# A change to a kernel

A Trainium2 kernel in raw Bass. Each change is traced through the code before it is run; then its result is given, and at the end why.

## The inputs

From the reference program:

~~~python
D_MODEL = 1024
BATCH = 1
SEQ = 512
DEPTH = 2
N_MIXERS = 2
RMS_EPS = 1e-6
LN_EPS = 1e-5
CHUNK = 128
A_WIDTH = 2 * D_MODEL
A_GROUPS = 8
A_GROUP_DIM = A_WIDTH // A_GROUPS
B_WIDTH = 3 * D_MODEL // 2
B_HEADS = 12
B_HEAD_DIM = B_WIDTH // B_HEADS
CONV_WIDTH = 4
RG_C = 8.0
N_A_LAYERS = (DEPTH + 1) // 2
N_B_LAYERS = DEPTH // 2
DEPTH_2 = 1
N_MEM = 256
EPS = 1e-6
FOX_HEADS = 8
FOX_HEAD_DIM = 64
FOX_WIDTH = FOX_HEADS * FOX_HEAD_DIM
Q_BLOCK = 128
GDN_HEADS = 4
GDN_HEAD_DIM = 128
GDN_WIDTH = GDN_HEADS * GDN_HEAD_DIM
CHUNK_2 = 64
MIX_WIDTH = FOX_WIDTH + GDN_WIDTH
IN_PROJ_SIZES = (FOX_WIDTH, FOX_WIDTH, FOX_WIDTH, FOX_HEADS,
                 GDN_WIDTH, GDN_WIDTH, GDN_WIDTH, GDN_WIDTH, GDN_HEADS, GDN_HEADS)
IN_PROJ_WIDTH = sum(IN_PROJ_SIZES)
SPLIT_POINTS = tuple(np.cumsum(IN_PROJ_SIZES)[:-1].tolist())
MEM_HEADS = 4
MEM_HEAD_DIM = D_MODEL // MEM_HEADS
D_FF = 2816
FFN_RESIDUAL_WEIGHT = 0.5
_drawn_inputs = setup_inputs
def setup_inputs(seed=0):
    out = dict(first_inputs(seed))
    for name, value in second_inputs(seed + 1).items():
        if name != "x":
            out[name + "_2"] = value
    return out
def setup_inputs(seed=0):
    import zlib
    import numpy as np
    out = dict(_drawn_inputs(seed))
    spreads = {}
    factors = {'a_ln_w': 3.056,
     'a_ln_b': 7.842,
     'b_gate_a_b': 8.0,
     'b_gate_x_b': 8.0,
     'ffn1_pre_norm_2': 3.209,
     'ffn1_post_norm_2': 4.552,
     'gdn_out_norm_2': 5.106,
     'mix_post_norm_2': 4.205,
     'mem_pre_norm_2': 4.91,
     'mem_kv_norm_2': 3.409,
     'mem_post_norm_2': 17.773,
     'ffn2_pre_norm_2': 87.209,
     'ffn2_post_norm_2': 158.943}
    for name, (base, spread) in spreads.items():
        noise = np.random.default_rng([zlib.crc32(name.encode()), seed]).standard_normal(out[name].shape)
        drawn = base * np.exp(spread * noise) if base else spread * noise
        out[name] = __import__('jax').numpy.asarray(drawn.astype(out[name].dtype))
    for name, factor in factors.items():
        out[name] = (out[name] * factor).astype(out[name].dtype)
    return out
~~~

## The kernel

This version passes the check below. Parts that the changes do not touch are left out, as marked.

~~~python
from contextlib import ExitStack
import numpy as np
import concourse.bass as bass
from concourse import mybir
F32 = mybir.dt.float32
F32R = mybir.dt.float32r
I32 = mybir.dt.int32
ALU = mybir.AluOpType
ACT = mybir.ActivationFunctionType
AX = mybir.AxisListType
P = 128
SEQ = 512
# ... lines 13 to 22 left out
FOXH, FOXD = 8, 64
GH, GD = 4, 128
CH = 64
# ... lines 26 to 32 left out
SLOT = (0, 6, 12, 17)
RMAX = 22
# ... lines 35 to 45 left out
    _at += _n
NVEC = _at
class Phase:
    def __init__(self, name, rounds, tiles):
        self.name, self.rounds, self.tiles = name, rounds, tiles
        self.units = UNITS[tiles]
        self.base = 0
    def used(self, r, j):
        return 4 * (self.base + r) + j + 1
PHASES = [
    Phase("a_v", 8, 16), Phase("a_ug", 16, 16), Phase("a_out", 8, 16),
    Phase("b_in", 12, 16), Phase("b_out", 8, 12),
    Phase("ffn1_up", 22, 16), Phase("ffn1_down", 8, 22),
    Phase("mem_k", 4, 16), Phase("fox_v", 2, 16), Phase("small", 2, 4), Phase("fox_qk", 4, 16),
    Phase("gdn_qkv", 6, 16), Phase("gdn_z", 2, 16), Phase("mix_out", 4, 16), Phase("mem_v", 4, 16), Phase("mem_q", 4, 16), Phase("mem_o", 4, 16),
    Phase("ffn2_up", 22, 16), Phase("ffn2_down", 8, 22),
]
PH = {ph.name: ph for ph in PHASES}
def number(phases):
    base = 0
    for ph in phases:
# ... lines 67 to 79 stand in the diff
                body(pair * 2 + parity, parity, pair)
# ... lines 81 to 86 stand in the diff
        eng.sem_inc(passed, 1)
def _members(kind, *parts):
    return [(f"{name}_{kind}", n) for name, n in parts]
STATS = ("s0", 1), ("s1", 1), ("s2", 1), ("s2b", 1), ("m", 1), ("f1", 1), ("s3", 1), ("mx", 1), ("s4", 1), ("mo", 1), ("s5", 1), ("f2", 1)
SPLITS = ("s0", KD), ("s1", KD), ("s2", KD), ("m", KD), ("s3", KD), ("m2", KD), ("s4", KD), ("s5", KD)
SQUARES = ("s0", KD), ("s1", KD), ("s2", 2 * KD), ("m", KD), ("s3", KD), ("s4", KD), ("s5", KD)
BRANCHES = ("f1", KD), ("mx", KD), ("mo", KD), ("f2", KD)
FFNS = ("a", KA), ("ffn1", KF), ("ffn2", KF)
SHARED = [
    _members("sum", *(s for s in STATS if s[0] != "s2b")), _members("diag", *STATS), _members("rows", *STATS), _members("rb", *STATS),
    _members("hi", *SPLITS), _members("lo", *SPLITS), _members("sq", *SQUARES), _members("added", *SQUARES),
    *(_members(kind, *BRANCHES) for kind in ("f", "sq", "added")),
    _members("x", ("f1", KD), ("mx", KD), ("mo", KD - 3), ("f2", KD - 3)),
    *(_members(kind, *FFNS) for kind in ("tg", "tu", "y", "yh", "yl")),
    _members("sg", *FFNS[1:]), _members("neg", ("lam", 1), ("rows", 1)), _members("exp", ("lam", 1), ("rows", 1)),
    *(_members(kind, ("gl", 2 * GH), ("go", GH)) for kind in ("sq", "sums", "diags", "spread", "scaled")),
    *([(f"b_{b}", n * KB), (f"g_{g}", n * 3 * GH)] for b, g, n in (("xb", "xb", 1), ("xc0", "c0", 1), ("taps", "taps", 2), ("xc", "conv", 1))),
    *(_members(kind, ("fx", FOXH * TOK), ("ma", MH * TOK)) for kind in ("s", "nm", "e", "p", "t", "pt")),
    [("causal", 2), ("masks", 28)], [("b_thg", KB), ("g_th", 4 * GH)], [("b_sg", KB), ("fx_r", FOXH * TOK)],
    [("raw_first0", 16), ("mem_in", 32)], [("raw_first1", 16), ("stored", 16 * KD)],
# ... lines 107 to 121 left out
    def due(self, name, value):
        return self(name), value + self.start.get(name, 0)
class Chain:
    def __init__(self, eng, sem):
        self.eng, self.sem, self.at, self.n = eng, sem, 0, 0
    def __call__(self, instruction):
        instruction.then_inc(self.sem, 1)
        self.at = self.at + 1
        self.n += 1
        self.eng.wait_ge(self.sem, self.at)
def first(r):
    return isinstance(r, int) and r == 0
def build(nc, dram, out, phases=PHASES, dump=None):
# ... lines 135 to 137 left out
    with ctx:
        base = 16640
        def place(name, at_kib, shape, dt=F32):
            return nc.alloc_sbuf_tensor_at(name, [P] + shape, dt, offset=base + int(at_kib * KIB))
# ... lines 142 to 146 left out
        RAW = place("raw_weights", 144, [2, RMAX, P])
        WH = place("weights_hi", 166, [RMAX, P], F32R)
# ... lines 149 to 157 left out
        def vec(name, k=0):
            return V_[:, bass.ds(VEC[name] + k, 1)] if not isinstance(k, int) else V_[:, VEC[name] + k:VEC[name] + k + 1]
        PS = [ctx.enter_context(nc.psum_tensor(f"bank{i}", [P, SEQ], F32))[:, :] for i in range(8)]
        S = Sems(nc, ctx)
        due = S.due
        units_ready, units_used = S("units_ready"), S("units_used")
        def wait(eng, sem, value):
            wait_alone(eng, sem, value, S("scalar_passed") if eng is nc.scalar else S("gpsimd_passed"))
# ... lines 166 to 177 left out
        B_XB = place("b_xb", YAT + 62, [2, SEQ + 8])
        B_XC = place("b_xc", YAT + 66.5, [2, SEQ])
        B_TG = place("b_tg", YAT + 70.5, [2, SEQ])
        B_TMP = place("b_temps", YAT + 74.5, [10, SEQ])
        Y_H = place("ffn_y_hi", YAT, [KF, SEQ], F32R)
        Y_L = place("ffn_y_lo", YAT + 44, [KF, SEQ], F32R)
        def sp_loads(sp):
            for ph in phases:
                src = dram[ph.name]
                def body(r, parity, pair, ph=ph, src=src):
                    if isinstance(r, int) and ph.base + r == 0:
                        at = 0
                        for j, n in enumerate(ph.units):
                            sp.dma_start(RAW[:, 0, at:at + n, :].rearrange("p t n -> p (t n)"), src[0][:, at * P:(at + n) * P]).then_inc(S(f"raw_first{j}"), 16)
                            at += n
                        return
                    if not (isinstance(r, int) and ph.base + r < 2):
                        sp.wait_ge(units_ready, 4 * (ph.base - 1) + 4 * r)
                    sp.dma_start(RAW[:, parity, 0:ph.tiles, :].rearrange("p t n -> p (t n)"), src[r]).then_inc(S(f"raw{parity}"), 16)
                rounds(sp, ph, body)
        def split_unit(pool, ph, r, j, parity):
# ... lines 199 to 209 stand in the diff
            for ph in phases:
                if ph.name == "gdn_qkv":
                    pool_fox(pool)
                if ph.name in ("gdn_qkv", "gdn_z"):
                    continue
                after_first = None
                if ph.name == "a_ug":
                    pool_causal_w_s(pool)
                elif ph.name == "fox_qk":
                    pool_causal_mask(pool)
                elif ph.name == "mix_out":
                    pool_fox_lo(pool)
                    pool_levels(pool)
                    pool_gates(pool)
                elif ph.name == "ffn2_up":
                    after_first = lambda: pool_residuals(pool, "mo", "mem_post", 1.0, F2)
                def body(r, parity, pair, ph=ph, after_first=after_first):
                    very_first = isinstance(r, int) and ph.base + r == 0
                    if not very_first:
                        loaded(pool, ph, parity, pair)
                    for j in range(4):
                        if very_first:
                            pool.wait_ge(*due(f"raw_first{j}", 16))
                        split_unit(pool, ph, r, j, parity)
                    if first(r) and after_first:
                        after_first()
                rounds(pool, ph, body)
        def feature_tile(pe, ph, r, js, ps, xh, xl, ready=None):
            k, last_k = 0, sum(ph.units[j] for j in js) - 1
            for j in js:
                pe.wait_ge(units_ready, ph.used(r, j))
                for t in range(ph.units[j]):
                    if ready:
                        ready(k)
                    wh, wl = WH[:, SLOT[j] + t, :], WL[:, SLOT[j] + t, :]
# ... lines 245 to 248 left out
                last.then_inc(units_used, 1)
        def tile_pair(pe, ph, banks, xh, xl, ready):
            for k in range(KD):
                ready(k)
                for i in range(2):
# ... lines 254 to 256 left out
                    wh, wl = WH[:, SLOT[j] + t, :], WL[:, SLOT[j] + t, :]
# ... lines 258 to 260 left out
                    if j == 0 and t == 3:
                        last.then_inc(units_used, 1)
            last.then_inc(units_used, 3)
        def token_tiles(pe, ph, r, parity, banks, xh, xl, ready=None, free=None):
            for j in range(4):
# ... lines 266 to 269 left out
                wh = WH[:, SLOT[j]:SLOT[j] + 4, :].rearrange("p t n -> p (t n)")
                wl = WL[:, SLOT[j]:SLOT[j] + 4, :].rearrange("p t n -> p (t n)")
# ... lines 272 to 278 left out
                last.then_inc(units_used, 1)
        def bank_free(pe, name, r):
            if not (isinstance(r, int) and r < 2):
# ... lines 282 to 300 left out
        def dve_column(dve, step, name, ps, col, width, eps, n=TOK):
# ... lines 302 to 305 left out
        def dve_diag(dve, step, name, col, diag, n=TOK):
# ... lines 307 to 310 left out
        def act_split(act, name, k, parity, src, gain, ready, sq_scales=(None,)):
            ready()
            n = len(sq_scales)
            nc.scalar.activation(XH[:, k, :], src, ACT.Copy, scale=gain).then_inc(S(f"{name}_hi"), 1)
            for q, sc in enumerate(sq_scales):
                if not (isinstance(k, int) and k < 2):
                    wait(act, *due(f"{name}_added", (k - 1) * n))
                kw = {} if sc is None else {"scale": sc}
                nc.scalar.activation(T[:, 2 * q + parity, :], src, ACT.Square, **kw).then_inc(S(f"{name}_sq"), 1)
        def dve_split(dve, name, k, parity, src, gain, accs):
# ... lines 321 to 323 left out
            for q, acc in enumerate(accs):
                dve.wait_ge(*due(f"{name}_sq", k * n + (q + 1)))
                sq = T[:, 2 * q + parity, :]
                if first(k):
# ... lines 328 to 332 left out
        def act_rows(act, name, ps, dst, n=SEQ):
            wait(act, *due(f"{name}_rows", 1))
            nc.scalar.activation(dst, ps[:, 0:n], ACT.Copy).then_inc(S(f"{name}_rb"), 1)
# ... lines 336 to 339 left out
        def act_setup(act):
# ... lines 341 to 346 left out
            wait(act, *due("vecs_in", 16))
            for k in range(KD):
                act_split(act, "s0", k, k % 2, A_X[:, k, :], vec("norm0", k), lambda: wait(act, *due(f"x_in{k // 2}", 16)))
# ... lines 350 to 358 left out
        def pool_setup(pool):
            nc.gpsimd.memset(IDENT[:, :], 0.0).then_inc(S("ident"), 1)
            pool.wait_ge(*due("ident", 1))
            nc.gpsimd.affine_select(out=IDENT[:, :], in_=IDENT[:, :], compare_op=ALU.not_equal, fill=1.0, base=0,
                                    pattern=[[-1, P]], channel_multiplier=1).then_inc(S("ident"), 1)
        def pool_causal_w_s(pool):
            pool.wait_ge(*due("ws_in", 16))
            nc.gpsimd.affine_select(out=A_WS[:, :, :], in_=A_WS[:, :, :], compare_op=ALU.is_ge, fill=0.0, base=0,
                                    pattern=[[0, AG], [1, P]], channel_multiplier=-1).then_inc(S("ws_causal"), 1)
        def pe_a_v(pe):
            def body(r, parity, pair):
                def ready(k):
                    if isinstance(r, int) and r < 2:
                        pe.wait_ge(*due("s0_lo", k + 1))
                def free(i):
                    if not isinstance(r, int):
                        pe.wait_ge(*due("a_v_free", pair * 4 + (i - 3)))
                token_tiles(pe, PV, r, parity, PS[0:4], XH, XL, ready, free)
                if first(r):
                    pe.wait_ge(*due("ones", 1))
                    pe_sum(pe, "s0", ACC, PS[7])
                elif isinstance(r, int):
                    pe_spread(pe, "s0", DIAG, PS[6])
            rounds(pe, PV, body)
        def act_a_v(act):
            def body(r, parity, pair):
                if parity:
                    if isinstance(r, int):
                        wait(act, *due("s0_diag", 1))
                    wait(act, units_used, PV.used(r, 3))
                    for i in range(TOK):
                        nc.scalar.activation(A_V[:, i, bass.ds(pair * SEQ, SEQ)], PS[i], ACT.Gelu_apprx_tanh, scale=COL[:, i:i + 1]).then_inc(S("a_v_free"), 1)
                    if isinstance(r, int):
                        act_rows(act, "s0", PS[6], RB[:, :])
# ... lines 393 to 395 left out
            def body(r, parity, pair):
                if parity:
                    for i in range(TOK):
                        dve.wait_ge(*due("a_v_free", pair * 4 + (i + 1)))
                        step(nc.vector.bn_stats(BN[:, i, pair, :], A_V[:, i, bass.ds(pair * SEQ, SEQ)]))
# ... lines 401 to 406 left out
        def pe_a_ug(pe):
# ... lines 408 to 412 left out
            def body(r, parity, pair):
                for i, read in enumerate(("a_tu", "a_tg")):
                    bank_free(pe, read, r)
                    feature_tile(pe, PU, r, (2 * i, 2 * i + 1), PS[2 * parity + i], XH, XL)
                pe.wait_ge(*due("a_vn", r + 1))
                if not (isinstance(r, int) and r < 2):
                    pe.wait_ge(*due("a_s_read", r - 1))
                elif first(r):
                    pe.wait_ge(*due("ws_sums_copied", 2))
                for n in range(TOK):
                    last = nc.tensor.matmul(PS[4 + parity][:, n * P:(n + 1) * P], A_VN[:, parity, n, :], A_WS[:, pair, :], start=True, stop=True)
                last.then_inc(S("a_spatial"), 1)
            rounds(pe, PU, body)
        def act_a_ug(act):
            for half in range(2):
                wait(act, *due("ws_sums", half + 1))
                nc.scalar.activation(A_RS[:, 4 * half:4 * half + 4, :].rearrange("p g t -> p (g t)"), PS[4 + half], ACT.Copy).then_inc(S("ws_sums_copied"), 1)
            def body(r, parity, pair):
                wait(act, *due("a_tu", r + 1))
                nc.scalar.activation(T[:, 3, :], T[:, 0, :], ACT.Gelu_apprx_tanh).then_inc(S("a_gu"), 1)
                wait(act, *due("a_tg", r + 1))
                nc.scalar.activation(T[:, 4, :], T[:, 1, :], ACT.Tanh, scale=0.5).then_inc(S("a_th"), 1)
                wait(act, *due("a_y", r + 1))
                nc.scalar.activation(A_YH[:, r, :], T[:, 5, :], ACT.Copy).then_inc(S("a_yh"), 1)
            rounds(act, PU, body)
        def dve_a_ug(dve, step):
# ... lines 439 to 441 left out
            def body(r, parity, pair):
                if not (isinstance(r, int) and r < 2):
# ... lines 444 to 447 left out
                dve.wait_ge(units_used, PU.used(r, 1))
                nc.vector.tensor_tensor(T[:, 0, :], PS[2 * parity], RB[:, :], ALU.mult).then_inc(S("a_tu"), 1)
                dve.wait_ge(units_used, PU.used(r, 3))
# ... lines 451 to 466 left out
        def pe_a_out(pe):
            pe.wait_ge(*due("a_tg", PU.rounds))
            def body(r, parity, pair):
                bank_free(pe, "a_x", r)
                feature_tile(pe, PO, r, range(4), PS[parity], A_YH, A_YL,
                             (lambda k: pe.wait_ge(*due("a_yl", k + 1))) if first(r) else None)
            rounds(pe, PO, body)
        def act_a_out(act):
            wait(act, *due("a_yl", KA))
            act.dma_start(X[:, :, :], dram["x"]).then_inc(S("x_again"), 16)
            rounds(act, PO, lambda r, parity, pair: act_split(
                act, "s1", r, parity, X[:, r, :], vec("norm1", r), lambda: wait(act, *due("a_x", r + 1))))
        def dve_a_out(dve, step):
            dve.wait_ge(*due("x_again", 16))
            def body(r, parity, pair):
                dve.wait_ge(units_used, PO.used(r, 3))
                nc.vector.tensor_tensor(X[:, r, :], PS[parity], X[:, r, :], ALU.add).then_inc(S("a_x"), 1)
                dve_split(dve, "s1", r, parity, X[:, r, :], vec("norm1", r), [ACC])
            rounds(dve, PO, body)
        PB, PBO = PH["b_in"], PH["b_out"]
# ... lines 487 to 502 left out
        def act_exp_neg(act, name, e):
            wait(act, *due(f"{name}_neg", 1))
# ... lines 505 to 518 left out
        def act_b_loads(act):
            wait(act, units_used, PO.used(PO.rounds - 1, 3))
            act.dma_start(B_GW[:, :, :, :].rearrange("p h g n -> p (h g n)"), dram["b_gates"]).then_inc(S("gates_in"), 16)
        XB0 = 8
        def pe_b_in(pe):
            def gates(r, parity):
                pe.wait_ge(*due("b_xc", r + 1))
                pe.wait_ge(*due("b_stage", r + 1))
                if not (isinstance(r, int) and r < 2):
# ... lines 528 to 530 left out
            def body(r, parity, pair):
                if first(r):
                    pe.wait_ge(*due("a_x", PO.rounds))
                    tile_pair(pe, PB, PS[0:2], XH, XL, lambda k: pe.wait_ge(*due("s1_lo", k + 1)))
                    pe_sum(pe, "s1", ACC, PS[7])
                    return
                bank_free(pe, "b_xb", r)
                feature_tile(pe, PB, r, (0, 1), PS[2 * parity], XH, XL)
                second = isinstance(r, int) and r == 1
                if second:
                    pe_spread(pe, "s1", DIAG, PS[6])
                else:
                    gates(r - 1, 1 - parity)
                bank_free(pe, "b_tg", r)
                feature_tile(pe, PB, r, (2, 3), PS[2 * parity + 1], XH, XL)
                if second:
                    gates(0, 0)
            rounds(pe, PB, body)
            gates(PB.rounds - 1, 1)
        TR_, TL_, A2_, TI_, SQ_, THG, Y_, BT_, H_ = (B_TMP[:, i, :] for i in (0, 2, 3, 4, 5, 6, 7, 8, 9))
        A_OF = (T[:, 0, :], T[:, 1, :])
        def act_b_in(act):
            def gate_activations(r, parity):
                wait(act, *due("b_gates", 2 * r + 1))
                if not first(r):
                    wait(act, *due("b_m2", r))
                nc.scalar.activation(TR_, PS[4 + 2 * parity], ACT.Tanh, scale=0.5, bias=HBA[:, bass.ds(r, 1)]).then_inc(S("b_thr"), 1)
                wait(act, *due("b_gates", 2 * r + 2))
                nc.scalar.activation(TI_, PS[5 + 2 * parity], ACT.Tanh, scale=0.5, bias=HBX[:, bass.ds(r, 1)]).then_inc(S("b_thi"), 1)
                wait(act, *due("b_thr", r + 1))
                if not (isinstance(r, int) and r < 2):
                    wait(act, *due("b_scan", r - 1))
                nc.scalar.activation(A_OF[parity], TR_, ACT.Exp, scale=N4[:, bass.ds(r, 1)], bias=N4[:, bass.ds(r, 1)]).then_inc(S("b_a"), 1)
                nc.scalar.activation(TL_, TR_, ACT.Tanh, scale=P4[:, bass.ds(r, 1)], bias=P4[:, bass.ds(r, 1)]).then_inc(S("b_tl"), 1)
                wait(act, *due("b_a", r + 1))
                nc.scalar.activation(A2_, A_OF[parity], ACT.Square).then_inc(S("b_a2"), 1)
            def round_y(r):
                wait(act, *due("b_y", r + 1))
                nc.scalar.activation(B_YH[:, r, :], Y_, ACT.Copy).then_inc(S("b_yh"), 1)
            def side_and_root(r, parity):
                wait(act, *due("b_tg", r + 1))
                if not first(r):
                    wait(act, *due("b_sg", r))
                nc.scalar.activation(THG, B_TG[:, parity, :], ACT.Tanh, scale=0.5).then_inc(S("b_thg"), 1)
                wait(act, *due("b_m2", r + 1))
                if not first(r):
                    wait(act, *due("b_scan", r))
                nc.scalar.activation(SQ_, A2_, ACT.Sqrt).then_inc(S("b_mult"), 1)
            def body(r, parity, pair):
                if first(r):
                    wait(act, *due("gates_in", 16))
                    act_rows(act, "s1", PS[6], RB[:, :])
                wait(act, *due("b_xb", r + 1))
                nc.scalar.activation(B_XC[:, parity, :], B_XB[:, parity, XB0:XB0 + SEQ], ACT.Identity,
                                     scale=V_[:, bass.ds(VEC["conv"] + 3 * KB + r, 1)], bias=V_[:, bass.ds(VEC["conv_b"] + r, 1)]).then_inc(S("b_xc0"), 1)
# ... lines 586 to 597 stand in the diff
            side_and_root(last, 1)
            round_y(last)
        def dve_b_in(dve, step):
            dve_column(dve, step, "s1", PS[7][:, 0:4], COL, D, RMS_EPS)
            dve_diag(dve, step, "s1", COL, DIAG)
            def side(r, parity):
                dve.wait_ge(units_used, PB.used(r, 3))
                nc.vector.tensor_tensor(B_TG[:, parity, :], PS[2 * parity + 1], RB[:, :], ALU.mult).then_inc(S("b_tg"), 1)
            def conv(r, parity):
                dve.wait_ge(*due("b_xc0", r + 1))
                for tap in range(3):
                    tapped = nc.vector.scalar_tensor_tensor(
                        out=B_XC[:, parity, :], in0=B_XB[:, parity, XB0 - 3 + tap:XB0 - 3 + tap + SEQ],
                        scalar=V_[:, bass.ds(VEC["conv"] + tap * KB + r, 1)], in1=B_XC[:, parity, :], op0=ALU.mult, op1=ALU.add)
                    if tap < 2:
                        tapped.then_inc(S("b_taps"), 1)
                        dve.wait_ge(*due("b_taps", 2 * r + (tap + 1)))
                tapped.then_inc(S("b_xc"), 1)
                dve.wait_ge(*due("b_xc", r + 1))
            def scan(r, parity):
                if not first(r):
# ... lines 619 to 636 left out
            def side_gate(r, parity):
                if not first(r):
# ... lines 639 to 641 left out
            def body(r, parity, pair):
                if first(r):
                    dve.wait_ge(*due("s1_rb", 1))
                dve.wait_ge(units_used, PB.used(r, 1))
                nc.vector.tensor_tensor(B_XB[:, parity, XB0:XB0 + SEQ], PS[2 * parity], RB[:, :], ALU.mult).then_inc(S("b_xb"), 1)
                second = isinstance(r, int) and r == 1
                if not first(r):
                    side(r - 1, 1 - parity)
                    if not second:
                        scan(r - 2, parity)
                conv(r, parity)
                if not first(r):
                    input_term(r - 1, 1 - parity)
                    if not second:
                        low_y(r - 2)
                    root_term(r - 1)
                    side_gate(r - 1, 1 - parity)
            nc.vector.memset(B_XB[:, :, 0:8], 0.0).then_inc(S("b_pad"), 1)
            rounds(dve, PB, body)
            last = PB.rounds - 1
# ... lines 662 to 669 left out
        def pe_b_out(pe):
            def products(bank, j, ts):
                for t in ts:
                    k = 3 * j + t
                    pe.wait_ge(*due("b_yl", k + 1))
                    wh, wl = WH[:, SLOT[j] + t, :], WL[:, SLOT[j] + t, :]
# ... lines 676 to 679 left out
            def body(r, parity, pair):
                if first(r):
                    pe.wait_ge(*due("b_tg", PB.rounds - 1))
                    for j in range(3):
                        pe.wait_ge(units_ready, PBO.used(0, j))
                        products(PS[0], j, range(3)).then_inc(units_used, 1)
                    pe.wait_ge(units_ready, PBO.used(0, 3))
                    products(PS[0], 3, range(2))
                elif isinstance(r, int) and r == 1:
                    for j in range(3):
                        pe.wait_ge(units_ready, PBO.used(1, j))
                        products(PS[1], j, range(3))
                    products(PS[0], 3, range(2, 3)).then_inc(units_used, 4)
                    pe.wait_ge(units_ready, PBO.used(1, 3))
                    products(PS[1], 3, range(3)).then_inc(units_used, 1)
                else:
                    bank_free(pe, "b_x", r)
                    feature_tile(pe, PBO, r, range(4), PS[parity], B_YH, B_YL)
            rounds(pe, PBO, body)
        def act_b_out(act):
            rounds(act, PBO, lambda r, parity, pair: act_split(
                act, "s2", r, parity, X[:, r, :], NG[:, bass.ds(r, 1)], lambda: wait(act, *due("b_x", r + 1)),
                (None, vec("normf", r))))
        def dve_b_out(dve, step):
            def body(r, parity, pair):
                dve.wait_ge(units_used, PBO.used(r, 3))
                nc.vector.tensor_tensor(X[:, r, :], PS[parity], X[:, r, :], ALU.add).then_inc(S("b_x"), 1)
                dve.wait_ge(*due("b_x", r + 1))
                dve_split(dve, "s2", r, parity, X[:, r, :], NG[:, bass.ds(r, 1)], [ACC, ACC2])
            rounds(dve, PBO, body)
        def pe_ffn_up(pe, f, stat, before_bank, after_sum):
            ph = PH[f"{f}_up"]
            def body(r, parity, pair):
                if first(r):
                    pe.wait_ge(*due(before_bank[0], before_bank[1]))
                    tile_pair(pe, ph, PS[0:2], XH, XL, lambda k: pe.wait_ge(*due(f"{stat}_lo", k + 1)))
                    after_sum(0)
                    return
                for i, read in enumerate((f"{f}_tg", f"{f}_tu")):
                    bank_free(pe, read, r)
                    feature_tile(pe, ph, r, (2 * i, 2 * i + 1), PS[2 * parity + i], XH, XL)
                    if isinstance(r, int) and r == 1 and i == 0:
                        after_sum(1)
            rounds(pe, ph, body)
        def act_ffn_up(act, f):
            ph = PH[f"{f}_up"]
            def body(r, parity, pair):
                wait(act, *due(f"{f}_tg", r + 1))
                nc.scalar.activation(T[:, 2, :], T[:, 0, :], ACT.Silu).then_inc(S(f"{f}_sg"), 1)
                wait(act, *due(f"{f}_y", r + 1))
                nc.scalar.activation(Y_H[:, r, :], T[:, 3, :], ACT.Copy).then_inc(S(f"{f}_yh"), 1)
            rounds(act, ph, body)
        def dve_ffn_up(dve, step, f):
            ph = PH[f"{f}_up"]
            def body(r, parity, pair):
                dve.wait_ge(units_used, ph.used(r, 1))
                nc.vector.tensor_tensor(T[:, 0, :], PS[2 * parity], RB[:, :], ALU.mult).then_inc(S(f"{f}_tg"), 1)
                dve.wait_ge(units_used, ph.used(r, 3))
                nc.vector.tensor_tensor(T[:, 1, :], PS[2 * parity + 1], RB[:, :], ALU.mult).then_inc(S(f"{f}_tu"), 1)
                dve.wait_ge(*due(f"{f}_tu", r + 1))
                dve.wait_ge(*due(f"{f}_sg", r + 1))
                nc.vector.tensor_tensor(T[:, 3, :], T[:, 1, :], T[:, 2, :], ALU.mult).then_inc(S(f"{f}_y"), 1)
                dve.wait_ge(*due(f"{f}_yh", r + 1))
                nc.vector.tensor_tensor(Y_L[:, r, :], T[:, 3, :], Y_H[:, r, :].bitcast(F32), ALU.subtract).then_inc(S(f"{f}_yl"), 1)
            rounds(dve, ph, body)
        def act_branch_tile(act, n, k, parity, src, to=F):
            nc.scalar.activation(to[:, k, :], src, ACT.Copy).then_inc(S(f"{n}_f"), 1)
            if not (isinstance(k, int) and k < 2):
                wait(act, *due(f"{n}_added", k - 1))
            nc.scalar.activation(T[:, parity, :], src, ACT.Square).then_inc(S(f"{n}_sq"), 1)
        def dve_branch_tile(dve, n, k, parity):
            dve.wait_ge(*due(f"{n}_sq", k + 1))
            if first(k):
# ... lines 753 to 756 left out
        def pe_ffn_down(pe, f, n, after=None):
            ph = PH[f"{f}_down"]
            def body(r, parity, pair):
                if first(r):
                    pe.wait_ge(*due(f"{f}_tu", PH[f"{f}_up"].rounds))
                bank_free(pe, f"{n}_sq", r)
                feature_tile(pe, ph, r, range(4), PS[parity], Y_H, Y_L,
                             (lambda k: pe.wait_ge(*due(f"{f}_yl", k + 1))) if first(r) else None)
                if after and isinstance(r, int):
                    after(r)
            rounds(pe, ph, body)
        def act_ffn_down(act, f, n, after=None):
            ph = PH[f"{f}_down"]
            def body(r, parity, pair):
                wait(act, units_used, ph.used(r, 3))
                act_branch_tile(act, n, r, parity, PS[parity])
                if after and isinstance(r, int):
                    after(r)
            rounds(act, ph, body)
        def dve_ffn_down(dve, step, f, n, after=None):
            def body(r, parity, pair):
                dve_branch_tile(dve, n, r, parity)
                if after and isinstance(r, int):
                    after(r)
# ... lines 781 to 783 left out
        def dve_residual(dve, step, n, k, gain, weight, f, pooled=False):
# ... lines 785 to 800 left out
        def x_ready(n, k, pooled):
# ... lines 802 to 805 left out
            return due(f"{n}_x", k + 1 - sum(q < k for q in POOL_TILES))
        def dve_join(dve, step, n, gain, weight, nxt, next_gain, f=F, pooled=False):
# ... lines 808 to 813 left out
        def act_join(act, n, nxt, next_gain, before=None, pooled=False):
            for k in range(KD):
                if before:
                    before(k)
                act_split(act, nxt, k, k % 2, X[:, k, :], vec(next_gain, k), lambda: wait(act, *x_ready(n, k, pooled)))
# ... lines 819 to 877 left out
        def act_mem_norm(act, r):
            if r == 1:
                act_rows(act, "m", PS[4], MROW, n=MEM)
                for k in range(KD):
                    act.wait_ge(*due("m_scaled", k + 1))
                    nc.scalar.activation(MK_HI[:, k, :], MK_RAW[:, k, :], ACT.Copy).then_inc(S("m_hi"), 1)
# ... lines 884 to 896 left out
        def pe_mem_keys(pe):
            def body(r, parity, pair):
                if first(r):
                    pe.wait_ge(*due("m_lo", KD))
                for i in range(2):
                    if not (isinstance(r, int) and r < 2):
                        pe.wait_ge(*due("mk", r * 2 + (i - 3)))
                    feature_tile(pe, PMK, r, (2 * i, 2 * i + 1), key_bank(2 * parity + i), MK_HI, MK_LO)
                if first(r):
                    pe_sum(pe, "f1", ACC, PS[7])
                elif isinstance(r, int) and r == 1:
                    pe_spread(pe, "f1", DIAG, PS[6])
            rounds(pe, PMK, body)
        def act_mem_key(act, k):
            act.wait_ge(units_used, PMK.used(k // 2, 2 * (k % 2) + 1))
            nc.scalar.activation(MKT[k], key_bank(k), ACT.Copy).then_inc(S("mk"), 1)
        def act_mem_keys(act):
# ... lines 914 to 916 left out
            def before(k):
                if k == 4:
                    act.wait_ge(units_used, PMK.used(3, 3))
# ... lines 920 to 939 left out
        def pool_causal_mask(pool):
            pool.wait_ge(units_used, PH["mem_k"].used(3, 3))
            nc.gpsimd.memset(CM, 0.0).then_inc(S("causal"), 1)
            pool.wait_ge(*due("causal", 1))
            nc.gpsimd.affine_select(out=CM, in_=CM, compare_op=ALU.is_ge, fill=-1e30, base=0, pattern=[[-1, P]], channel_multiplier=1).then_inc(S("causal"), 1)
        def pool_mask(pool, i):
# ... lines 946 to 950 left out
            def keep(m, op, pattern, base, cm, fill=0.0):
                done(nc.gpsimd.affine_select(out=m, in_=m, compare_op=op, fill=fill, base=base, pattern=pattern, channel_multiplier=cm))
# ... lines 953 to 966 left out
        def pe_mix_in(pe):
            def fox_v(r, parity, pair):
                if first(r):
# ... lines 970 to 972 left out
                if first(r):
# ... lines 974 to 977 left out
            for r in range(2):
                for j in range(4):
                    k = 4 * r + j
                    pe.wait_ge(units_ready, PSM.used(r, j))
                    wh, wl = WH[:, SLOT[j], :], WL[:, SLOT[j], :]
                    nc.tensor.matmul(PS[4], wh, XH[:, k, :], start=k == 0, stop=False)
                    nc.tensor.matmul(PS[4], wl, XH[:, k, :], start=False, stop=False)
                    nc.tensor.matmul(PS[4], wh, XL[:, k, :], start=False, stop=k == KD - 1).then_inc(units_used, 1)
            def fox_qk(r, parity, pair):
                if first(r):
# ... lines 988 to 996 left out
        def pe_mix_half(pe, t, half):
# ... lines 998 to 1007 left out
            for q in range(4):
                k = 4 * half + q
                wh, wl, ps = WH[:, SLOT[j] + q, :], WL[:, SLOT[j] + q, :], PS[5 + t % 2]
# ... lines 1011 to 1013 left out
            last.then_inc(units_used, 1)
        def dve_mix_read(dve, t):
            ph, r, i = mix_tile(t)
            dve.wait_ge(units_used, ph.used(r, 2 * i + 1))
# ... lines 1018 to 1038 left out
        def act_mix_start(act, t):
# ... lines 1040 to 1042 left out
            nc.scalar.activation(T[:, 2 + t % 2, :], G_XB[t % 2][:, 8:8 + SEQ], ACT.Copy, scale=vec("gconv", 3 * NCONV + t)).then_inc(S("g_c0"), 1)
# ... lines 1044 to 1050 left out
        def act_mix_in(act):
            act.wait_ge(*due("s3_diag", 1))
            act.wait_ge(units_used, PFV.used(1, 3))
            for i in range(TOK):
                nc.scalar.activation(FV[:, i, :], PS[i], ACT.Copy, scale=COL[:, i:i + 1]).then_inc(S("fv"), 1)
# ... lines 1056 to 1061 left out
            nc.scalar.activation(COLS[:, :, 0:100], PS[5].rearrange("p (t c) -> p t c", t=TOK)[:, :, 0:100], ACT.Copy).then_inc(S("cols"), 1)
# ... lines 1063 to 1067 left out
        def dve_mix_in(dve, step):
# ... lines 1069 to 1072 left out
            dve.wait_ge(units_used, PSM.used(1, 3))
# ... lines 1074 to 1093 left out
            def fox_qk(r, parity, pair):
                dve.wait_ge(units_used, PFQ.used(r, 1))
                nc.vector.scalar_tensor_tensor(out=FQ[:, r, :], in0=PS[2 * parity], scalar=FOXD ** -0.5, in1=RB[:, :], op0=ALU.mult, op1=ALU.mult).then_inc(S("fq"), 1)
                dve.wait_ge(units_used, PFQ.used(r, 3))
# ... lines 1098 to 1100 left out
        def row_of(pe, at, n, i, ps):
            sel = IDENT[at:at + n, at + i:at + i + 1].to_broadcast([n, P])
            return nc.tensor.matmul(ps, sel, R_[at:at + n, :], start=True, stop=True)
# ... lines 1104 to 1187 left out
        def act_fox(act):
            MXC, SUMC = SC[:, 0:32], SC[:, 32:64]
            for i in range(STEPS + 3):
                h, qt = divmod(i, TOK)
                if i < STEPS:
                    if qt == 0:
# ... lines 1194 to 1196 left out
                        nc.scalar.activation(T[:, h % 2, :], PS[7], ACT.Copy).then_inc(S("fx_rowc"), 1)
# ... lines 1198 to 1208 left out
                if 0 <= j < STEPS:
# ... lines 1210 to 1213 left out
                    nc.scalar.activation(FPT[:, jh % 2, 0:jq + 1, jq * P:(jq + 1) * P], PS[2 + j % 2][:, 0:(jq + 1) * P].rearrange("p (k q) -> p k q", q=P), ACT.Copy).then_inc(S("fx_pt"), 1)
# ... lines 1215 to 1217 left out
        def act_fox_out(act, m):
            act.wait_ge(*due("fx_o", 2 * m + 2))
            nc.scalar.activation(FQ[:, m, :], PS[4], ACT.Copy).then_inc(S("fx_oc"), 1)
        def act_fox_hi(act):
            act.wait_ge(units_used, PGZ.used(1, 3))
            act.wait_ge(*due("fx_oc", FOXH // 2))
            for m in range(FOXH // 2):
                nc.scalar.activation(XH[:, m, :], FQ[:, m, :], ACT.Copy).then_inc(S("fx_hi"), 1)
# ... lines 1226 to 1315 left out
        def act_gdn_products(act):
# ... lines 1317 to 1320 left out
            for h in range(GH):
                act.wait_ge(*due("g_row", h + 1))
                nc.scalar.activation(GR[:, h, :], PS[h % 2], ACT.Copy).then_inc(S("g_gr"), 1)
# ... lines 1324 to 1429 left out
        def act_levels(act):
            for m in range(TOK, TOK * len(LEVELS)):
# ... lines 1432 to 1434 left out
                nc.scalar.activation(T[:, m % TOK, :], PS[m % 2], ACT.Copy).then_inc(S("g_uc"), 1)
# ... lines 1436 to 1454 left out
        def pe_chunks(pe):
# ... lines 1456 to 1472 left out
            for i in range(NCHUNK):
# ... lines 1474 to 1484 left out
                for h in range(GH):
                    at = h * P + CH * (i % 2)
                    nc.tensor.matmul(PS[2 + p % 2][:, at:at + CH], GST[:, i % 2, h * P:(h + 1) * P], GQKV[:, h, i * CH:(i + 1) * CH], start=i % 2 == 0 and h == 0, stop=False)
# ... lines 1488 to 1510 left out
        def act_chunks(act):
            for p in range(TOK):
                act.wait_ge(*due("g_w", p + 1))
                nc.scalar.activation(GWN[:, p, :], PS[p % 2], ACT.Copy, scale=-1.0).then_inc(S("g_wn"), 1)
                act.wait_ge(*due("g_uraw", p + 1))
                nc.scalar.activation(GU_[:, p, :], PS[2 + p % 2], ACT.Copy).then_inc(S("g_uu"), 1)
            for p in range(TOK):
                act.wait_ge(*due("c_o", p + 1))
                nc.scalar.activation(GO[:, :, tile_of(p)], heads(PS[2 + p % 2]), ACT.Copy).then_inc(S("c_oc"), 1)
# ... lines 1520 to 1523 left out
            for h in range(GH):
                act.wait_ge(*due("go_scaled", h + 1))
                nc.scalar.activation(XH[:, 4 + h, :], T[:, 4 + h % 2, :], ACT.Copy).then_inc(S("mx_hi"), 1)
# ... lines 1527 to 1564 left out
        def pe_branch(pe, ph, n, ready=None):
            def body(r, parity, pair):
                for i in range(2):
                    if not (isinstance(r, int) and r < 2):
                        pe.wait_ge(*due(f"{n}_sq", r * 2 + (i - 3)))
                    feature_tile(pe, ph, r, (2 * i, 2 * i + 1), PS[2 * parity + i], XH, XL, ready if first(r) and i == 0 else None)
            rounds(pe, ph, body)
        def act_branch(act, ph, n, to):
            def body(r, parity, pair):
                for i in range(2):
                    wait(act, units_used, ph.used(r, 2 * i + 1))
                    if not (isinstance(r, int) and r == 0):
                        wait(act, *due(f"{n}_added", r * 2 + (i - 1)))
                    nc.scalar.activation(to[:, r * 2 + i, :], PS[2 * parity + i], ACT.Copy).then_inc(S(f"{n}_f"), 1)
                    nc.scalar.activation(T[:, i, :], PS[2 * parity + i], ACT.Square).then_inc(S(f"{n}_sq"), 1)
            rounds(act, ph, body)
        def dve_branch(dve, ph, n):
            def body(r, parity, pair):
                for i in range(2):
                    dve.wait_ge(*due(f"{n}_sq", r * 2 + (i + 1)))
                    if first(r) and i == 0:
                        nc.vector.tensor_copy(ACC, T[:, i, :]).then_inc(S(f"{n}_added"), 1)
                    else:
                        dve.wait_ge(*due(f"{n}_added", r * 2 + i))
                        nc.vector.tensor_tensor(ACC, ACC, T[:, i, :], ALU.add).then_inc(S(f"{n}_added"), 1)
            rounds(dve, ph, body)
        def act_mem_prepare(act):
            act.wait_ge(units_used, PMO.used(0, 0))
            act.dma_start(MRAW[:, :, :], dram["mem"]).then_inc(S("mem_in"), 16)
            act.wait_ge(*due("mem_in", 32))
            for k in range(KD):
                nc.scalar.activation(MXH[:, k, :], MRAW[:, k, :], ACT.Copy, scale=vec("mem_kv", k)).then_inc(S("m2_hi"), 1)
# ... lines 1597 to 1601 left out
        def pe_mem_kv(pe):
            def values(r, parity, pair):
                if first(r):
                    pe.wait_ge(*due("m2_lo", KD))
                def free(i):
                    if not (isinstance(r, int) and r < 2):
                        pe.wait_ge(*due("mv", pair * 2 + (i - 1)))
                token_tiles(pe, PMV, r, parity, PS[4:6], MXH, MXL, None, free)
                if first(r):
                    pe_sum(pe, "mx", ACC, PS[7])
                elif isinstance(r, int) and r == 1:
                    pe_spread(pe, "mx", DIAG, PS[6])
            rounds(pe, PMV, values)
            def queries(r, parity, pair):
                if first(r):
# ... lines 1617 to 1620 left out
                for i in range(2):
                    if not (isinstance(r, int) and r < 2):
                        pe.wait_ge(*due("mq", r * 2 + (i - 3)))
                    feature_tile(pe, PMQ, r, (2 * i, 2 * i + 1), PS[2 * parity + i], XH, XL)
                    if isinstance(r, int) and r == 1 and i == 0:
                        pe_spread(pe, "s4", DIAG, PS[6])
            rounds(pe, PMQ, queries)
        def act_mem_kv(act):
            def values(n):
                act.wait_ge(units_used, PMV.used(2 * n + 1, 3))
                for i in range(KM):
                    nc.scalar.activation(MVR[:, i, n * SEQ:(n + 1) * SEQ], PS[4 + i], ACT.Copy, scale=MCOL[:, i:i + 1]).then_inc(S("mv"), 1)
# ... lines 1633 to 1636 left out
        def dve_mem_kv(dve, step):
# ... lines 1638 to 1643 left out
            def queries(r, parity, pair):
                for i in range(2):
                    dve.wait_ge(units_used, PMQ.used(r, 2 * i + 1))
# ... lines 1647 to 1676 left out
        def act_mem_attention(act):
            MXC, SUMC = SC[:, 0:32], SC[:, 32:64]
            for i in range(MSTEPS + 4):
# ... lines 1680 to 1686 left out
                if 0 <= j < MSTEPS:
# ... lines 1688 to 1691 left out
                    nc.scalar.activation(MPT[:, jh % 2, :, tile_of(jq)], PS[2 + j % 2][:, 0:MEM].rearrange("p (k q) -> p k q", q=P), ACT.Copy).then_inc(S("ma_pt"), 1)
# ... lines 1693 to 1697 left out
        def act_mem_hi(act, t):
            act.wait_ge(*due("ma_o", t + 1))
            nc.scalar.activation(XH[:, t, :], PS[4 + t % 2], ACT.Copy).then_inc(S("ma_hi"), 1)
# ... lines 1701 to 1866 left out
def layout(i):
# ... lines 1868 to 1876 left out
    a["b_in"] = _tiles(w, [(m, KB + m) for m in range(KB)])
# ... lines 1878 to 1884 left out
    FOX, GDN = FOXH * FOXD, GH * GD
    at = np.cumsum([0, FOX, FOX, FOX, FOXH, GDN, GDN, GDN, GDN, GH, GH])
    part = [w[:, at[n]:at[n + 1]] for n in range(10)]
# ... lines 1888 to 1927 left out
~~~

## The check

Each version is built for the chip and then run in the instruction-level simulator with its race detector on. The run must end, and the outputs must be finite and agree with the reference within bounds. A version can fail by a data race, a semaphore race, a deadlock, NaN or inf, wrong values, a read of memory that it has not written, or a refusal by the build. The simulator fills memory that was never written with NaN and refuses most reads of bytes that still belong to an earlier tile.

## Change 1, to the kernel above

~~~diff
--- before.py
+++ after.py
@@ -67,13 +67,13 @@
         ph.base = base
         base += ph.rounds
         assert ph.rounds % 2 == 0
-def rounds(eng, ph, body, step=None):
+def rounds(eng, ph, body, step=None, last_apart=False):
     before = step.n if step else 0
     for parity in range(2):
         body(parity, parity, 0)
     if ph.rounds > 2:
         per_pair = step.n - before if step else 0
-        with eng.Fori(1, ph.rounds // 2) as pair:
+        with eng.Fori(1, ph.rounds // 2 - last_apart) as pair:
             if per_pair:
                 step.at = pair * per_pair + before
             for parity in range(2):
@@ -81,6 +81,9 @@
         if step:
             assert step.n == before + 2 * per_pair, "a pair's steps differ from the peeled pair's"
             step.at = step.n = before + per_pair * (ph.rounds // 2)
+        if last_apart:
+            for parity in range(2):
+                body(ph.rounds - 2 + parity, parity, ph.rounds // 2 - 1)
 def wait_alone(eng, sem, value, passed):
     eng.wait_ge(sem, value)
     if not isinstance(value, int):
@@ -199,11 +202,21 @@
             n, at = ph.units[j], sum(ph.units[:j])
             hi, lo = WH[:, SLOT[j]:SLOT[j] + n, :], WL[:, SLOT[j]:SLOT[j] + n, :]
             raw = RAW[:, parity, at:at + n, :]
-            if not (isinstance(r, int) and ph.base + r == 0):
-                wait(pool, units_used, 4 * (ph.base - 1) + j + 1 + 4 * r)
-            nc.gpsimd.tensor_scalar(hi, raw, 1.0, 0.0, ALU.mult, ALU.add).then_inc(S("units_hi"), 1)
+            if not act_rounds_hi(ph, r, j):
+                if not (isinstance(r, int) and ph.base + r == 0):
+                    wait(pool, units_used, 4 * (ph.base - 1) + j + 1 + 4 * r)
+                nc.gpsimd.tensor_scalar(hi, raw, 1.0, 0.0, ALU.mult, ALU.add).then_inc(S("units_hi"), 1)
             pool.wait_ge(*due("units_hi", 4 * ph.base + j + 1 + 4 * r))
             nc.gpsimd.tensor_tensor(lo, raw, hi.bitcast(F32), ALU.subtract).then_inc(units_ready, 1)
+        def act_rounds_hi(ph, r, j):
+            return ph.name == "b_in" and j < 2 and not (isinstance(r, int) and r < 2)
+        def act_unit_hi(act, ph, r, j, parity, pair):
+            n, at = ph.units[j], sum(ph.units[:j])
+            if j == 0:
+                wait(act, *due(f"raw{parity}", pair * 16 + (8 * ph.base + 16 * parity)))
+            wait(act, units_used, 4 * (ph.base - 1) + j + 1 + 4 * r)
+            wait(act, S("units_hi"), 4 * ph.base + j + 4 * r)
+            nc.scalar.activation(WH[:, SLOT[j]:SLOT[j] + n, :], RAW[:, parity, at:at + n, :], ACT.Copy).then_inc(S("units_hi"), 1)
         def loaded(pool, ph, parity, pair):
             pool.wait_ge(*due(f"raw{parity}", pair * 16 + (8 * ph.base + 16 * parity)))
         def pool_split(pool):
@@ -586,12 +599,15 @@
                 if not (isinstance(r, int) and r < 2):
                     wait(act, *due("b_gates", 2 * r - 2))
                 nc.scalar.activation(B_ST[:, parity, :, :], B_GW[:, r, :, :], ACT.Copy).then_inc(S("b_stage"), 1)
+                if not (isinstance(r, int) and r in (0, PB.rounds - 1)):
+                    for j in range(2):
+                        act_unit_hi(act, PB, r + 1, j, 1 - parity, pair + parity)
                 if not first(r):
                     gate_activations(r - 1, 1 - parity)
                     if not (isinstance(r, int) and r == 1):
                         round_y(r - 2)
                     side_and_root(r - 1, 1 - parity)
-            rounds(act, PB, body)
+            rounds(act, PB, body, last_apart=True)
             last = PB.rounds - 1
             round_y(last - 1)
             gate_activations(last, 1)
~~~

### Trace

**1. The diff, hunk by hunk.**
- `rounds` gains `last_apart`. The `Fori` end drops by one, and the last pair is emitted as Python integers after the loop.
- `split_unit` skips the Pool `units_used` wait and the `hi` write when `act_rounds_hi` is true. It keeps the `units_hi` wait and the `lo` write. The buffers are WH, WL and RAW.
- `act_rounds_hi` and `act_unit_hi` are new. The second waits on `raw{parity}`, `units_used` and `units_hi`, writes WH from RAW on ScalarE, and increments `units_hi`.
- `act_b_in`'s body calls `act_unit_hi` for round r+1, j = 0 and 1, and its `rounds` call uses `last_apart=True`.

**2. Coverage of rounds.** PB has 12 rounds and base 8+16+8 = 32. Pool peels rounds 0 and 1 and loops pairs 1..5. With integer r < 2 the predicate is false, so Pool makes all four highs there. In the loop r is symbolic, so j = 0 and 1 of rounds 2..11 are left to ScalarE.

On ScalarE the peeled bodies are 0 and 1, `Fori(1, 6 - True)` gives pairs 1..4 (r = 2..9), then integer bodies 10 and 11 run with pair 5. The guard skips only integer r = 0 and r = 11. Bodies 1..10 therefore make the units of rounds 2..11, exactly the missing set, each once.

**3. Parity and pair arguments.** The call is `act_unit_hi(act, PB, r + 1, j, 1 - parity, pair + parity)`.
- Body 1 passes round 2, parity 0, pair 1.
- Body 6 passes round 7, parity 1, pair 3.
- Body 9 passes round 10, parity 0, pair 5.
- Body 10 passes round 11, parity 1, pair 5.

All four match round = 2·pair + parity.

**4. Is the raw wait value right?** For round 2 it is `raw0` ≥ 16 + 256 + 0 = 272. Global round 34 is the 17th increment of `raw0`, since rounds 2, 4, ..., 34 are 17 loads and round 0 uses `raw_first`. 17·16 = 272. For round 11 it is `raw1` ≥ 80+256+16 = 352. Odd rounds 1..43 are 22 loads, which is 352.

Could a later load fill the count early? The next load into the same half waits for `units_ready` at the end of the round two before it, so two loads on one of these semaphores are not in flight together. The Trainium skill's DMA page warns about that case; it does not arise.

**5. Can the DMA overwrite RAW under ScalarE's read?** `sp.wait_ge(units_ready, 4 * (ph.base - 1) + 4 * r)` requires all lows of round r-2. Pool's low for j follows `units_hi` at that unit, and ScalarE raises it on completing its read. The chain is read, `units_hi`, low, `units_ready`, DMA.

**6. WH and WL reuse.** For round 2, j = 0, ScalarE waits `units_used` ≥ 4·31+1+8 = 133, which is PB.used(1, 0) = 4·33+1. PE has then finished with slot 0 of round 1. PE in turn had waited on `units_ready`, so Pool's low read of the old WH is finished too.

Pool no longer waits on `units_used` before writing WL for j < 2. Does anything still hold that write? Pool waits `units_hi` at 4·32+0+1+8 = 137, which can only come from ScalarE's write, and that sits after ScalarE's `units_used` wait. PE reads the new WH after `units_ready`, raised by a low that followed the high. Both directions are ordered.

**7. `units_hi` now has two incrementing engines. Can a wait be met by the wrong one?**
- Before round 2 the value is 136. ScalarE j = 0 waits ≥ 128+0+8 = 136, so Pool's high for (1, 3) is counted. It raises 137.
- ScalarE j = 1 waits ≥ 137 and raises 138.
- Pool waits 137 for low 0 and 138 for low 1, and only then issues high 2 (139), and after low 2, high 3 (140).
- ScalarE's round 3 waits ≥ 140.

The increments form one total order, and each threshold names exactly one set of completions. In round 11 the values are 172, 173, 174, 175, 176, and b_out (base 44) begins at 4·44 = 176 on Pool alone. Pool uses `due` where ScalarE uses `S("units_hi")` bare. An offset would matter, but no printed group of SHARED names `units_hi`, and the counter runs from global round 0, so an offset is unlikely. The left-out part of SHARED is not seen.

**8. Does ScalarE block in a cycle?** Body r first waits `b_xb` ≥ r+1, which DVE raises after `PB.used(r, 1)`. PE has then finished units 0 and 1 of round r, and all of round r-1 before them.
- `units_used` for (r, 0) and (r, 1) is thus already met.
- `units_hi` of (r, 3) needs Pool's highs 2 and 3 of round r, which need `units_used` (r-1, 2) and (r-1, 3), both met. They also need highs (r, 0) and (r, 1), issued in ScalarE's body r-1 (or by Pool when r = 1).
- `raw` of round r+1 needs the lows of round r-1, earlier on Pool.

None of these depends on something later in ScalarE's body r. Does anyone ahead need it? PE's round r units 2 and 3 come after `gates(r - 1)`, which needs `b_stage` ≥ r, raised in ScalarE's body r-1, and `b_xc` ≥ r, from DVE body r-1. At r = 1, `gates(0, 0)` comes last, and the stage of round 0 is already made. PE's round r+1 needs units that body r produces before its `gate_activations`. DVE's round r scan of r-2 needs activations of ScalarE's body r-1. At the end, body 11 makes no unit, and b_out belongs to Pool. No cycle appears.

**9. The peeled last pair.** Bodies 10 and 11 take integer branches: `first(r)` is false, `r < 2` is false, and `r == 1` is false. The stage wait is `b_gates` ≥ 18, then 20. Body 11 runs `gate_activations(10, 0)`, `round_y(9)` and `side_and_root(10, 0)`, as the loop did. The tail `round_y(10)` and `gate_activations(11, 1)` follows unchanged. Integer waits skip the `scalar_passed` increment; the printed lines never wait on that counter. No `step` is passed, so the counting assertion is untouched. Other callers have `last_apart` False, so `6 - False` keeps their range.

**10. Operand legality and values.** ScalarE reads and writes SBUF, and both views are [128, 4, 128], at 16-tile units of four. The output is F32R, as in `act_split`'s XH write. Copy is in every table set according to the Trainium skill's ScalarE page, so no wrong-table result arises. If ScalarE's rounding differed from Pool's in the last bit, `lo = raw - hi` would absorb it, since Pool subtracts the actual `hi`.

**11. Neighbours on ScalarE.** The added activations sit between the `b_stage` copy and `gate_activations`. They touch WH and RAW only, neither of which those instructions use. Whether the additional register expressions in the loop fit the builder cannot be seen from the page.

**12. Weighing.** No fault was found. The riskiest new access is Pool's WL write for j < 2 without its own `units_used` wait. It is closed by `wait(act, units_used, 4 * (ph.base - 1) + j + 1 + 4 * r)` together with Pool's `units_hi` wait. The next risk is the shared counter, closed by `wait(act, S("units_hi"), 4 * ph.base + j + 4 * r)`. The forecast is a pass.

Verdict before the run: it passes the check (chance of passing: 88 in 100).

### Result

The version passed the check. It also gave the right result on a Trainium2 chip.

## Why change 1 passed

A near version deadlocked:

~~~text
DeadlockException: Deadlock detected!
simulate(): machine quiescent with 49 timeline(s) still parked — deadlock:
  core 0 I-1006: parked on SemWait { wait: SyncWait { sync_type: semaphore, id: 111, ant_name: Some("units_hi"), wait_mode: sem_ge_imm, wait_value: Some(133), wait_reg: None }, receive_overhead_ns: 35 }
  core 0 I-10401: parked on SemWait { wait: SyncWait { sync_type: semaphore, id: 131, ant_name: Some("s0_rb"), wait_mode: sem_ge_imm, wait_value: Some(2), wait_reg: None }, receive_overhead_ns: 11 }
[cut]
~~~

From that version to this one:

~~~diff
--- before.py
+++ after.py
@@ -210,5 +210,5 @@
             nc.gpsimd.tensor_tensor(lo, raw, hi.bitcast(F32), ALU.subtract).then_inc(units_ready, 1)
         def act_rounds_hi(ph, r, j):
-            return ph.name == "b_in" and j < 2 and not first(r)
+            return ph.name == "b_in" and j < 2 and not (isinstance(r, int) and r < 2)
         def act_unit_hi(act, ph, r, j, parity, pair):
             n, at = ph.units[j], sum(ph.units[:j])
@@ -600,5 +600,5 @@
                     wait(act, *due("b_gates", 2 * r - 2))
                 nc.scalar.activation(B_ST[:, parity, :, :], B_GW[:, r, :, :], ACT.Copy).then_inc(S("b_stage"), 1)
-                if not (isinstance(r, int) and r == PB.rounds - 1):
+                if not (isinstance(r, int) and r in (0, PB.rounds - 1)):
                     for j in range(2):
                         act_unit_hi(act, PB, r + 1, j, 1 - parity, pair + parity)
~~~

The tight spot is round 1 of `b_in`. ScalarE's body 0 runs, right after its `gates_in` wait, `act_rows(act, "s1", PS[6], RB[:, :])`, which waits for PE's spread. PE issues `pe_spread(pe, "s1", DIAG, PS[6])` in its round 1 only after `feature_tile(pe, PB, r, (0, 1), ...)`, which needs units 0 and 1 of round 1.

If ScalarE made those highs, they would stand behind `act_rows` in its own order, closing a cycle. The near version did that: its predicate `not first(r)` gave it round 1. Its message parks one instruction on `units_hi` at 133 = 4·32+0+1+4·1, which is Pool's wait for (1, 0). Another is parked on `s0_rb` at 2, likely DVE's `dve.wait_ge(*due("s1_rb", 1))` under the shared semaphore with an offset of 1. That copy is what `act_rows` would have made.

Here `not (isinstance(r, int) and r < 2)` leaves round 1 to Pool, and `r in (0, PB.rounds - 1)` keeps body 0 from making a unit. Body 1 makes round 2's highs after `act_rows` is done, from counts that PE and Pool reach without it.

The deciding rule comes from the code: each engine's waits block what follows on it, so a producer must not stand behind a wait that needs its product. The message confirms it.

The trace in hindsight. The forecast was right. Steps 2, 7 and 8 decided it: coverage of rounds 2..11, one order of increments on `units_hi`, and no cycle for bodies 1 onward.

The gap is in step 8: it never names `act_rows` in body 0 or the spread in PE's round 1, the closest point to a deadlock, and step 12 ranks the WL write as riskiest instead. Step 2's facts do close that point, since Pool makes round 1.

Step 7 rested on the left-out part of SHARED for the offset of `units_hi`, and step 11 left open whether the loop's register expressions fit the builder. The pass settles the build, and shows no offset that harms this run.

To carry over. When work moves to another engine's in-order stream, check the first peeled rounds for one-time waits standing ahead of the new work, and follow whether the awaited result itself needs that work.
